# A change to a kernel

A Trainium2 kernel in raw Bass. Each change is traced through the code before it is run; then its result is given, and at the end why.

## The inputs

From the reference program:

~~~python
D_MODEL = 2048
BATCH = 1
SEQ = 128
DEPTH = 4
DEC_BATCH = 1
DEC_SEQ = 256
PAST_LEN = 128
GRID_W = 64
N_MIXERS = 3
N_A = (DEPTH + 2) // 3
N_B = (DEPTH + 1) // 3
N_C = DEPTH // 3
NORM_EPS = 1e-6
MLA_HEADS = 16
QK_NOPE = 128
QK_ROPE = 64
V_HEAD = 128
KV_LORA = 512
MLA_WIDTH = MLA_HEADS * V_HEAD
MLA_NQ = MLA_HEADS * (QK_NOPE + QK_ROPE)
MLA_IN = MLA_NQ + KV_LORA + QK_ROPE + MLA_WIDTH
ROPE_BASE = 10000.0
Q_BLOCK = 128
S5_WIDTH = D_MODEL
S5_GROUP = 16
S5_GROUPS = S5_WIDTH // S5_GROUP
S5_STATE = 64
DT_MIN = 1e-3
DT_MAX = 1e-1
GLA_HEADS = 4
GLA_DK = D_MODEL // 2 // GLA_HEADS
GLA_DV = D_MODEL // GLA_HEADS
GATE_RANK = 16
GATE_NORM = 16.0
GLA_CHUNK = 64
GLA_NK = GLA_HEADS * GLA_DK
GLA_NV = GLA_HEADS * GLA_DV
GLA_IN = 2 * GLA_NK + 2 * GLA_NV + 2 * GATE_RANK
kernel_name = "hybrid_diffusion_mla_s5_gla_step"
~~~

## The kernel

This version passes the check below. Parts that the changes do not touch are left out, as marked.

~~~python
from contextlib import ExitStack
import numpy as np
import concourse.bass as bass
from concourse import mybir
ALU = mybir.AluOpType
ACT = mybir.ActivationFunctionType
AX = mybir.AxisListType
F32 = mybir.dt.float32
U32 = mybir.dt.uint32
F32R = mybir.dt.float32r
P = 128
D = 2048
KT = D // P
CTX, LAT, PAST = 128, 256, 128
TOK = CTX + LAT
# ... lines 16 to 20 left out
GC = 512
# ... lines 22 to 26 left out
SG, SC, SN, ST = 128, 16, 64, 8
SCH = TOK // ST
# ... lines 29 to 38 left out
HB, SLICE = 16, 752
# ... lines 40 to 43 left out
    half = ROPE // 2
# ... lines 45 to 91 left out
def summed_sets(layers):
    def chunks(name, first, end):
        per = chunks_of(name)
        return [(name, n // per, n % per) for n in range(first, end)]
    gla = {("qa2", 0): (2, 2, 2, 2), ("ka2", 0): (2, 2, 2, 2), ("va2", 0): (2, 2, 0, 0), ("r1_2", 0): (3, 3, 3, 3),
           ("qb2", 0): (3, 3, 3, 3), ("kb2", 0): (3, 3, 3, 3), ("vb2", 0): (3, 3, 2, 0)}
    def evenly(groups, keys):
        n = 16 * len(groups)
        return groups, [keys[i * len(keys) // n] for i in range(n)]
# ... lines 101 to 107 stand in the diff
             (12928, 13632, 13448, 12928)),
            evenly(range(40, 44), chunks("out2", 2, 14)) + (out_place,),
            evenly(range(44, 48), chunks("q3", 1, 31)) + ((9216, 9728, 10240, 9216),)]
SILU_PLACED = {0: 0, 1: 1, 2: 2, 3: 3, 4: 4, 6: 5, 7: 6}
def dense_order(layers):
    return [(name, g, s) for name, groups, _ in layer_jobs(layers) for g in range(groups) for s in range(chunks_of(name))]
def summed_steps(layers):
    steps, loads, dense = {}, {}, dense_order(layers)
    for groups, keys, _ in summed_sets(layers):
        for n, a in enumerate(groups):
            for k in range(16):
                key = keys[16 * n + k]
                steps.setdefault(key, []).append((a, k))
                if k % 4 == 0:
                    loads.setdefault(dense[dense.index(key) + 1], []).append((a, k // 4))
    return steps, loads
def ring_order(layers):
    after_, loads = ada_after(layers), summed_steps(layers)[1]
    ring = [("ada", a, s) for a in range(ADA_START) for s in range(4)]
    for key in dense_order(layers):
        ring.append(key)
        if key[:2] in after_:
            ring.append(("ada", after_[key[:2]], key[2]))
# ... lines 131 to 141 stand in the diff
        def sb(name, shape, dt=F32):
            return ctx.enter_context(nc.sbuf_tensor(name, shape, dt))
        def sem(name):
            return ctx.enter_context(nc.semaphore(name))
        raw = sb("raw", [P, 4, 4, GC])
        with nc.sbuf_tensor("w_hi", [P, 2, 4, GC], F32R) as w_hi, nc.sbuf_tensor("w_lo", [P, 2, 4, GC], F32R) as w_lo:
            pass
        mrow = sb("mrow", [P, 8 * 2 * GC])
# ... lines 150 to 165 left out
        SETS = summed_sets(layers)
# ... lines 167 to 186 left out
        banks = [ctx.enter_context(nc.psum_tensor(f"bank{i}", [P, 512], F32)) for i in range(8)]
# ... lines 188 to 191 left out
        ada_summed = sem("ada_summed")
# ... lines 193 to 195 left out
        lo_ready = sem("lo_ready")
# ... lines 197 to 200 left out
        bank_taken = [sem(f"bank_taken{m}") for m in range(4)]
# ... lines 202 to 214 left out
            def at(self, name):
                assert stage_names[self.n] == name, (stage_names[self.n], name)
                self.eng.drain().then_inc(stage_done, 1)
                self.n += 1
                self.eng.wait_ge(stage_done, 3 * self.n)
        def chunk(name, g, s):
            return DENSE[name, g, s]
        def taken_before(name, g, m):
            return sum(m in banks_of(*k) for k in groups_[:groups_.index((name, g))])
# ... lines 224 to 226 left out
        def chunk_summed(eng, n):
            name, g, s = dense[n]
            if not banks_used(name):
                eng.wait_ge(kv_ready, 4 * sum(not banks_used(k[0]) for k in dense[:n + 1]))
            elif s == chunks_of(name) - 1:
                eng.wait_ge(sums_ready, SUMS[name, g] + banks_used(name))
            else:
                eng.wait_ge(chunk_used, sum(k[2] < chunks_of(k[0]) - 1 and banks_used(k[0]) > 0 for k in dense[:n + 1]))
        def raw_of(name, g, s):
            return raw[:, RING[name, g, s] % 4, :, :]
        def all_tiles(slot, cols):
            return slot.rearrange("p k n -> p (k n)")[:, 0:KT * cols].rearrange("p (k n) -> p k n", n=cols)
        def load_chunk(sp, name, g, s, src, cols):
            r = RING[name, g, s]
            if r >= 4:
                before, n, q = ring[r - 4]
                if before == "ada" and n >= ADA_TENSOR:
                    sp.wait_ge(ada_summed, sums_before(n) + 8 * (q + 1))
                elif before == "ada":
                    sp.wait_ge(ada_used, 4 * n + q + 1)
                else:
                    sp.wait_ge(lo_ready, chunk(before, n, q) + 1)
# ... lines 249 to 263 left out
        def load_job(sp, name, groups, weight, col0, cols=GC):
            load_parts(sp, name, weight, col0, cols, 0, 4 * groups)
        def load_parts(sp, name, weight, col0, cols, first, end):
            wv = weight.rearrange("(s k p) n -> s p k n", k=4, p=P)
            for n in range(first, end):
                g, s = n // 4, n % 4
                load_part(sp, name, g, s, wv[s, :, :, col0 + g * cols:col0 + (g + 1) * cols], cols)
        def tile_sums(pe, name, g, s, n_tile, tiles, cols=GC, bank_wait=None, halves_of_w=("hi", "lo")):
# ... lines 272 to 274 left out
            if "hi" in halves_of_w and s == 0 and m < 4 and taken_before(name, g, m):
                pe.wait_ge(bank_taken[m], taken_before(name, g, m))
# ... lines 277 to 294 left out
        def group_sums(pe, name, g, tiles, cols=GC, bank_wait=None, between=None, ahead=None, inputs=None, summed=0, tile_done=None):
            for s in range(chunks_of(name)):
                in_two = s < chunks_of(name) - 1
                pe.wait_ge(hi_ready, chunk(name, g, s) + 1)
                if inputs:
                    pe.wait_ge(h_lo_ready, h_quarter(inputs, s))
# ... lines 301 to 303 left out
                pe.wait_ge(lo_ready, chunk(name, g, s) + 1)
# ... lines 305 to 312 left out
                if s == 0 and inputs and bank_wait:
# ... lines 314 to 321 left out
        def glr_sums(pe, l):
            name, width = f"glr{l}", 4 * GRANK
            pe.wait_ge(lo_ready, chunk(name, 0, 0) + 1)
            slot = chunk(name, 0, 0) % 2
            hi, lo = (all_tiles(w[:, slot, :, :], width) for w in (w_hi, w_lo))
            pe.wait_ge(bank_taken[3], taken_before(name, 0, 3))
            first_banks(l)(3)
            for q in range(4):
                pe.wait_ge(h_lo_ready, h_quarter(f"norm{l}", q))
# ... lines 331 to 335 left out
        def sums_before(a):
            return 32 * (a - ADA_TENSOR) + SET_OF[a]
# ... lines 338 to 361 left out
        def pe_ada_take(pe, f):
            groups, _, places = SETS[f]
            pe.wait_ge(ada_summed, sums_before(groups[-1]) + 33)
# ... lines 365 to 376 left out
        def dve_ada_step(a, k):
# ... lines 378 to 389 left out
            for o in (2 * (k % 4), 2 * (k % 4) + 1):
                kk, c = ((0, 0), (1, 0), (0, 1), (2, 0), (1, 1), (3, 0), (2, 1), (3, 1))[o]
                done = sums_before(a) + 8 * s + o
                if done > (o != 1):
                    nc.vector.wait_ge(ada_summed, done - (o != 1))
                got = raw_of("ada", a, s)[:, kk, :]
                at = 8 * (a - SETS[f][0][0]) + 2 * s + c
                nc.vector.scalar_tensor_tensor(out=got if c else products_of(f), in0=got, scalar=1.0, in1=banks[4 + c][:, :], op0=ALU.mult,
                                               op1=ALU.mult, accum_out=sums_of(f)[:, kk, at:at + 1]).then_inc(ada_summed, 1)
            if k == 15 and a == SETS[f][0][-1]:
                nc.vector.drain().then_inc(ada_summed, 1)
# ... lines 401 to 409 left out
        def pool_silu(pool, r):
            c0, c1, _, _ = SETS[[f for f in SILU_PLACED if SILU_PLACED[f] == r][0]][2]
            to = view(c0, 2, c1 - c0)[:, :, 0:GC]
            for q in range(4):
                nc.gpsimd.dma_start(to[32 * q:32 * q + 32, :, :],
                                    silu_dram[:, q * GC:(q + 1) * GC].unsqueeze(0).broadcast_to([32, 2, GC])).then_inc(silu_in, 16)
# ... lines 416 to 440 left out
        def split_chunk(eng, name, g, s):
# ... lines 442 to 465 left out
            elif eng == "pool":
                nc.gpsimd.wait_ge(hi_ready, n + 1)
                nc.gpsimd.wait_ge(lo_ready, n)
                for part in parts:
                    dst, src_ = pick(w_lo, *part)
                    nc.gpsimd.tensor_tensor(dst, src_, pick(w_hi, *part)[0], ALU.subtract).then_inc(lo_ready, 1)
            else:
                nc.vector.wait_ge(hi_ready, n + 1)
                if by_pool(n - 1):
                    nc.vector.wait_ge(lo_ready, n)
# ... lines 476 to 478 left out
                nc.vector.drain().then_inc(lo_ready, 1)
# ... lines 480 to 492 left out
        def stream(eng, name, write=None, between=None, ahead=None):
            groups = [j[1] for j in jobs if j[0] == name][0]
            for g in range(groups):
                for s in range(1, chunks_of(name) + 1):
                    if ahead:
                        ahead(g, s)
                    steps = SUM_STEPS.get((name, g, s - 1), []) if eng == "dve" else []
                    early = 1 if steps and steps[0][1] % 4 else 0
                    for a, k in steps[:early]:
                        dve_ada_step(a, k)
                    if (g, s) == (0, 1) and (name in SPLIT_IN_NORM or name in SPLIT_IN_ATTENTION):
                        pass
                    elif s < chunks_of(name):
                        if not (eng == "dve" and by_pool(chunk(name, g, s))):
                            split_chunk(eng, name, g, s)
                    else:
                        split_next(eng, name, g)
                    if s == 1 and eng == "act" and (name, g - 1) in ADA_AFTER:
                        act_ada(ADA_AFTER[name, g - 1])
                    for a, k in steps[early:]:
                        dve_ada_step(a, k)
                    if between:
                        between(g, s)
                if write:
                    write(g)
            if eng == "act" and (name, groups - 1) in ADA_AFTER:
                act_ada(ADA_AFTER[name, groups - 1])
        def bank_ready(eng, name, g, m):
            eng.wait_ge(sums_ready, SUMS[name, g] + m + 1)
        def bank_free(eng, m):
            eng.drain().then_inc(bank_taken[m], 1)
# ... lines 524 to 528 left out
        def split_h(eng, quarters=range(4), h32=h32):
# ... lines 530 to 538 left out
        def act_copy(out, in_):
# ... lines 540 to 545 left out
        def vec(name, at=0, n=16):
# ... lines 547 to 622 left out
        def pe_program(pe):
            st = Stages(nc.tensor)
# ... lines 625 to 658 left out
        def pe_norm(pe, l):
# ... lines 660 to 670 left out
            for t in range(NT) if l != layers[0] else ():
                pe.wait_ge(diag_ready, NT * (parked(l) - 1) + t + 1)
                if t == 0:
                    for k in (3, 4, 5, 6, 7, 11, 12, 13, 14, 15):
                        turn(k, t)
                    for m in banks_of(f"out{l - 1}", 3):
                        pe.wait_ge(bank_taken[m], taken_before(f"out{l - 1}", 3, m) + 1)
# ... lines 678 to 694 left out
        def pe_turn_gates(pe, l):
            if l % 3 == 2:
                pe.wait_ge(bank_taken[3], taken_before(f"out{l}", 1, 3))
            pe.wait_ge(gates_ready, 2 * parked(l) - 1)
            nc.tensor.transpose(gates_turned_at(l), G_small.rearrange("p c k -> p (c k)"), ident[:, :]).then_inc(gates_turned, 1)
        def pe_out(pe, l):
# ... lines 701 to 703 left out
            def bank_wait(g):
                def second(m):
                    pe.wait_ge(bank_taken[0], taken_before(f"out{l}", 2, 0))
# ... lines 707 to 710 left out
            for g in range(4):
                def between(s, g=g):
# ... lines 713 to 722 left out
        def pe_mla(pe, st, l):
# ... lines 724 to 731 left out
            def between(g):
                return (lambda s: pe_s5_between(pe, 4 * g + s)) if l == 0 else None
            for g in range(8):
                group_sums(pe, f"q{l}", g, [P] * 3, bank_wait=first_banks(l) if g == 0 else None, between=between(g), ahead=ahead(g),
                           inputs=f"norm{l}" if g == 0 else None)
# ... lines 737 to 773 left out
        def act_keys(act, l, n):
# ... lines 775 to 779 left out
            if 5 <= n < 9:
                act.wait_ge(kv_turned, 4 * nth(l) + n - 4)
                act_copy(ckvT[:, n - 5, :], banks[6 + (n - 5) % 2][:, :]).then_inc(kv_turned_copied, 1)
# ... lines 783 to 830 left out
        def copy_piece(eng, l, pair, j):
            unit, copy = {"act": (nc.scalar, act_copy), "dve": (nc.vector, nc.vector.tensor_copy)}[eng]
# ... lines 833 to 842 left out
        def pe_attention(pe, st, l):
            base = 16 * nth(l)
            def piece(pair, j):
                n = 2 * base + 4 * pair + j
                if j == 0:
                    pe.wait_ge(lo_ready, chunk(f"ukv{l}", pair // 4, pair % 4) + 1)
# ... lines 849 to 905 left out
            def first_output(n_tile):
                if n_tile == 0:
                    pe.wait_ge(lo_ready, chunk(f"out{l}", 0, 0) + 1)
                    pe.wait_ge(h_lo_ready, h_quarter(f"mix{l}", 0))
# ... lines 910 to 934 left out
        def act_program(act):
            st = Stages(nc.scalar)
# ... lines 937 to 981 left out
        def act_out(act, l):
# ... lines 983 to 1004 left out
            def between(g, s):
# ... lines 1006 to 1009 left out
        def act_mla(act, st, l):
# ... lines 1011 to 1029 left out
            def ckv_write(g):
                if l == 0:
# ... lines 1032 to 1034 left out
                    act.wait_ge(s5_k_stored, 16 * ST * HB)
# ... lines 1036 to 1043 left out
            def gate_write(g):
                if (l, g) == (0, 3):
                    act.wait_ge(ada_summed, sums_before(19) + 33)
# ... lines 1047 to 1052 left out
            def between(g, s):
                act_keys(act, l, 4 * g + s - 1)
                if (g, s) == (3, 4):
                    chunk_summed(nc.scalar, chunk(f"gate{l}", 3, 2))
                    for kt in range(4):
                        act_copy(ckv_hi[:, kt, :], ckvT[:, kt, :]).then_inc(ckv_hi_ready, 1)
# ... lines 1059 to 1096 left out
        def dve_program(dve):
            st = Stages(nc.vector)
# ... lines 1099 to 1161 left out
        def dve_out(dve, l):
            v, n = nc.vector, parked(l) - 1
            def between(g, s):
# ... lines 1165 to 1178 left out
            def write(g):
                if g == 0:
                    dve.wait_ge(gates_moved, 16 * 2 * (n + 1))
                for t in range(NT):
# ... lines 1183 to 1186 left out
                    if bank < 4:
                        tt.then_inc(bank_taken[bank], 1)
# ... lines 1189 to 1205 left out
        def dve_mla(dve, st, l):
# ... lines 1207 to 1225 left out
            def between(g, s):
# ... lines 1227 to 1288 left out
            dve.wait_ge(h_lo_ready, h_quarter(f"mix{l}", 1))
# ... lines 1290 to 1344 left out
        def pe_gla(pe, st, l):
# ... lines 1346 to 1369 left out
            def turning(h):
                def between(s):
# ... lines 1372 to 1376 left out
            group_sums(pe, f"qa{l}", 0, [P] * 4, bank_wait=first_banks(l), between=qa_between)
# ... lines 1378 to 1383 left out
            group_sums(pe, f"r1_{l}", 0, [P] * 4, bank_wait=after_unit(1), between=turning(0))
# ... lines 1385 to 1391 left out
            group_sums(pe, f"r3_{l}", 0, [P] * 4, bank_wait=after_unit(3), between=turning(2))
# ... lines 1393 to 1406 left out
        def pe_unit(pe, l, h):
# ... lines 1408 to 1437 left out
            pe.wait_ge(bank_taken[3], taken_before(group, 0, 3))
# ... lines 1439 to 1442 left out
            for t in range(1, NT):
                pe.wait_ge(bank_taken[t], taken_before(group, 0, t))
# ... lines 1445 to 1459 left out
            pe.wait_ge(bank_taken[0], taken_before(group, 0, 0))
# ... lines 1461 to 1465 left out
        def act_gla(act, st, l):
# ... lines 1467 to 1482 left out
            def r_write(h):
                def write(g):
                    for m in range(4):
# ... lines 1486 to 1488 left out
                        nc.scalar.drain().then_inc(bank_taken[m], 1)
# ... lines 1490 to 1509 left out
            def head_decays(h, group):
                def between(g, s):
# ... lines 1512 to 1547 left out
        def act_unit(act, h):
# ... lines 1549 to 1555 left out
            act_copy(g_kdT, banks[3][:, :].rearrange("p (d n) -> p d n", d=2)).then_inc(g_kd_copied, 1)
            for d, to in enumerate((6, 3)):
                act.wait_ge(g_sc_ready, 4 * h + 2 * d + 1)
                act_copy(g_s[d][:, 0, :], banks[to][:, :]).then_inc(g_sc_act, 1)
# ... lines 1560 to 1565 left out
        def dve_gla(dve, st, l):
# ... lines 1567 to 1661 left out
            def gate(h, half):
# ... lines 1663 to 1752 left out
        def fetch_x(pool, l):
            pool.wait_ge(h_lo_ready, h_quarter(f"mix{l}", 3))
# ... lines 1755 to 1759 left out
            for t, n in enumerate(X_BACK):
                if l != layers[-1]:
                    pool_splits(f"out{l}", X_BACK[t - 1] if t else 3 + (l != 1), n)
                else:
                    pool.wait_ge(lo_ready, chunk(f"out{l}", n // 4, n % 4) + 1)
# ... lines 1765 to 1776 left out
        def pool_gla(pool, l):
            pool.wait_ge(h_lo_ready, h_quarter(f"norm{l}", 3))
# ... lines 1779 to 1798 left out
        hT_words = scratch[:, 0:6144]
# ... lines 1800 to 1851 left out
        wbt_dram = nc.dram_tensor("s5_in_dram", (16, P, 2048), F32, kind="Internal").ap()
        ca_dram = nc.dram_tensor("s5_out_dram", (HB, P, 2, 2, 4, 128), F32, kind="Internal").ap()
        k_dram = nc.dram_tensor("s5_k_dram", (HB, ST, SC, 8, 128), F32, kind="Internal").ap()
# ... lines 1855 to 1899 left out
        def take_b(eng, copy, f):
# ... lines 1901 to 1903 left out
            for d in range(2):
                to = bcp[:, :, 128 * d + 64 * r:128 * d + 64 * r + 64].rearrange("p b (g q) -> p b g q", q=SC)[:, :, :, q:q + 4]
                cp = copy(to.rearrange("p b g a -> p a b g"), got[:, :, d, :, :])
# ... lines 1907 to 1915 left out
        def act_s5_fills(act, a):
            for f in FILL_AFTER[a]:
# ... lines 1918 to 1925 left out
                else:
                    take_b(act, act_copy, f).then_inc(fill_taken["act"], 1)
        def dve_s5_fills(dve):
            v = nc.vector
            for f in range(FILL_POW, FILL_B):
# ... lines 1931 to 1940 left out
                for d in range(2):
                    for at, n in ((POWERS_IN, 7), (POWERS_OUT, 8)):
# ... lines 1943 to 1947 left out
                        cp = v.tensor_copy(to, got[:, 0:m, d, :, :])
                cp.then_inc(fill_taken["dve"], 1)
# ... lines 1950 to 2147 left out
        def act_s5_in_firsts(act, hb):
# ... lines 2149 to 2153 left out
            for d in range(2):
                cp = act_copy(wb[:, d, :, :, 112 - 112 * d:128 - 112 * d].rearrange("p r g q -> p (r g) q"),
                              bc[hb % 2][:, 128 * d:128 * d + 128].rearrange("p (a q) -> p a q", q=SC))
            cp.then_inc(s5_w_ready, 1)
        def act_s5_out_firsts(act, hb):
            if hb >= 2:
                act.wait_ge(s5_ca_stored[hb % 2], 16 * 2 * (hb // 2))
            for d in range(2):
                for r in range(2):
                    at = 256 + 128 * d + 64 * r
                    cp = nc.scalar.activation(ca[hb % 2][:, d, r, :, 128 * d:128 * d + SC],
                                              bc[hb % 2][:, at:at + 64].rearrange("p (g q) -> p g q", g=4), ACT.Copy,
                                              scale=-1.0 if r else 1.0)
            cp.then_inc(s5_c_ready, 1)
        def act_s5_blocks(act, hb):
            act.wait_ge(bc_in[hb % 2], 16 * (hb // 2 + 1))
            act.wait_ge(s5_w_ready, 2 * (hb + 1))
            for g2 in range(2):
                rows = slice(64 * g2, 64 * g2 + 64)
                cp = act_copy(bd.rearrange("p d r g n -> p (d r g) n")[rows, :, 16 * g2:16 * g2 + 16],
                              bc[hb % 2][rows, 0:256].rearrange("p (a q) -> p a q", q=SC))
            cp.then_inc(s5_bd_ready, 1)
        def act_s5_kernels(act, hb):
            act.wait_ge(s5_k_ready, hb + 1)
            if hb:
                act.wait_ge(s5_k_stored, 16 * ST * hb)
# ... lines 2180 to 2201 left out
        def pool_s5_prepare(pool):
            for hb in range(HB):
# ... lines 2204 to 2214 left out
                nc.gpsimd.dma_start(wbt_dram[hb], wbt[wbt_of(hb)].rearrange("p g h c n -> p (g h c n)")).then_inc(s5_w_stored[wbt_of(hb)], 16)
# ... lines 2216 to 2218 left out
            pool.wait_ge(s5_k_stored, 16 * ST * HB)
# ... lines 2220 to 2226 left out
        hs = [view(at, 50, 2, 2, 32) for at in (6400, 0)]
        s5_gateT = view(0, KT, TOK)
        s5_uT = view(6144, KT, TOK)
        SCE = SCH + 2
        s5_u = view(12800, SG, SCE)
        s5_z = view(12800, KT, TOK)
        s5_gate_back = view(6400, KT, TOK)
        scan_t = view(19200, 2, 2, 2, 64)
# ... lines 2235 to 2265 stand in the diff
        y_copied = sem("y_copied")
        y_turned = sem("y_turned")
        y_taken = sem("y_taken")
        state_moved = sem("state_moved")
        state_stored = sem("state_stored")
        def pool_s5(pool, l):
            pool.wait_ge(h_lo_ready, h_quarter(f"norm{l}", 3))
            nc.gpsimd.dma_start(st_rows, w["state_s5"].rearrange("a b d (g h) n r -> (a b d g) (h n r)", h=2))\
                .then_inc(h0_in, 16)
            nc.gpsimd.memset(s5_u[:, :, SCH:SCE], 0.0).then_inc(zeroed, 1)
            pool.wait_ge(zeroed, 2)
            for q in range(4):
# ... lines 2278 to 2283 left out
                for rows, col, tok in ((slice(112, 128), SCH, 0), (slice(0, 16), SCH + 1, CTX - 1)):
                    at = tok % ST * SCH + tok // ST
                    nc.gpsimd.dma_start(s5_u[rows, groups, col:col + 1],
                                        part[:, at:at + 1].rearrange("(g p) c -> p g c", p=SC),
                                        allow_slow_non_contiguous=True).then_inc(u_in, 16)
                for j in range(ST):
                    if j % 2 == 0:
                        pool.wait_ge(lo_ready, chunk(f"gate{l}" if q == 3 else f"u{l}", (q + 1) % 4, j // 2) + 1)
                    nc.gpsimd.dma_start(s5_u[16 * j:16 * j + 16, groups, 0:SCH],
                                        part[:, j * SCH:(j + 1) * SCH].rearrange("(g p) c -> p g c", p=SC))\
                        .then_inc(u_in, 16)
            for q in range(4):
                pool.wait_ge(gate_written, q + 1)
                if q == 3:
                    pool.wait_ge(gate_parked, 16 * 3)
                nc.gpsimd.dma_start(gate_dram[:, 4 * TOK * q:4 * TOK * (q + 1)].rearrange("p (a b) -> p a b", a=4),
                                    gate_quarter(l, q)).then_inc(gate_parked, 16)
            pool.wait_ge(gate_parked, 16 * 4)
# ... lines 2302 to 2306 left out
            nc.gpsimd.dma_start(outs[4].rearrange("a b d (g h) n r -> (a b d g) (h n r)", h=2), st_rows)\
                .then_inc(state_stored, 16)
            pool_splits(f"glu{l}", 2, 16)
            pool.wait_ge(state_stored, 16)
        def sp_s5_ahead(sp, l, n):
            if n == 0:
# ... lines 2313 to 2357 stand in the diff
        gate_written = sem("gate_written")
        half_in = [sem(f"half_in{n}") for n in range(2)]
        half_ready = [sem(f"half_ready{n}") for n in range(2)]
        half_taken = [sem("half_taken_act"), sem("half_taken_dve")]
# ... lines 2362 to 2373 stand in the diff
                    pe_turn_outputs(pe, l, k - 1)
            pe_turn_outputs(pe, l, 15)
            for half in range(2):
                for d in range(2):
                    for r in range(2):
                        at = 64 * d + 32 * half
                        mm = nc.tensor.matmul(banks[7][at:at + 32, r * P:(r + 1) * P], hs[half][:, 49 - d, d, r, :], ident[:, :],
                                              start=True, stop=True, skip_group_check=True)
            mm.then_inc(state_moved, 1)
            pe.wait_ge(y_taken, 15)
# ... lines 2384 to 2411 stand in the diff
                    w0 = (2 * gi + h) * 256 + (2 * d + r) * SN
                    mm = nc.tensor.matmul(bank[64 * h:64 * h + 64, at + r * SCE:at + (r + 1) * SCE],
# ... lines 2414 to 2436 stand in the diff
            for a in range(2):
                def out(b, h):
                    return banks[2 * (k % 2) + h][64 * b:64 * b + SCH, a * P:(a + 1) * P]
                for d in range(2):
                    for r in range(2):
                        for b in range(2):
                            for h in range(2):
                                rows, gi = slice(64 * h, 64 * h + 64), 2 * b + a
                                nc.tensor.matmul(out(b, h), hs[k // 8][rows, 0:SCH, d, r, 4 * (k % 8) + gi],
                                                 cak[k % 4][rows, d, r, gi, :], start=(d == 0 and r == 0), stop=False,
                                                 skip_group_check=True)
# ... lines 2448 to 2454 stand in the diff
            pe.wait_ge(y_copied, k + 1)
            if k >= 2:
                pe.wait_ge(y_taken, k - 1)
            for j in range(ST):
                for b in range(2):
                    rows = slice(64 * b, 64 * b + SCH)
                    mm = nc.tensor.matmul(banks[(4, 6)[k % 2]][64 * b:64 * b + 64, j * SCH:(j + 1) * SCH],
# ... lines 2462 to 2464 left out
        def act_s5(act, st, l):
            def u_write(g):
                for m in range(2):
                    bank_ready(nc.scalar, f"u{l}", g, m)
                    act_copy(s5_uT[:, 4 * g + m, :].rearrange("p (j c) -> p j c", j=ST),
                             banks[m][:, 0:TOK].rearrange("p (c j) -> p j c", j=ST))
                    bank_free(nc.scalar, m)
                nc.scalar.drain().then_inc(u_written_act, 1)
            stream("act", f"u{l}", u_write)
# ... lines 2474 to 2479 stand in the diff
                    bank_free(nc.scalar, m)
# ... lines 2481 to 2495 stand in the diff
                    act.wait_ge(y_turned, k - 1)
                for h in range(2):
                    cp = act_copy(y_cols(l, k % 2)[0:64 + SCH, :, :, h, :],
                                  banks[2 * (k % 2) + h][0:64 + SCH, 0:2 * P].rearrange("p (a j q) -> p j a q", a=2, j=ST))
                cp.then_inc(y_copied, 1)
# ... lines 2501 to 2523 left out
        def act_take_outputs(act, k):
            act.wait_ge(y_turned, k + 1)
            nc.scalar.activation(h32[:, k, :].rearrange("p (c j) -> p j c", j=ST),
                                 banks[(4, 6)[k % 2]][:, 0:TOK].rearrange("p (j c) -> p j c", j=ST), ACT.Gelu_apprx_tanh)\
                .then_inc(y_taken, 1)
        def take_half(eng, copy, half, k):
# ... lines 2530 to 2543 stand in the diff
            first_states = st_rows.rearrange("p (r d h g) -> p r d h g", r=2, d=2, h=2)
            for d, (zero, first) in enumerate(((0, 16), (15, 47))):
                v.memset(h_[:, zero, d, :, :], 0.0)
                v.tensor_copy(h_[:, first, d, :, :], first_states[:, :, d, half, :])
            v.drain()
        def dve_scan_steps(dve, half, steps):
            v = nc.vector
            h_ = hs[half]
            for s in steps:
                segs = 2 if s < 15 else 1
                if segs == 2:
                    cur, nxt = zip((slice(s, s + 17, 16), slice(s + 1, s + 18, 16)),
                                   (slice(15 - s, 48 - s, 32), slice(14 - s, 47 - s, 32)))
                else:
                    cur, nxt = zip((slice(16 + s, 17 + s), slice(17 + s, 18 + s)), (slice(47 - s, 48 - s), slice(46 - s, 47 - s)))
                for d in range(2):
                    if s:
                        dve.wait_ge(scan_moved, 6 * (31 * half + s - 1) + 4 + d + 1)
                    c_ = h_[:, cur[d], d, :, :].rearrange("p s r g -> p s (r g)")
                    v.tensor_tensor(scan_t[:, d, :, 0:segs, :], c_.unsqueeze(1).broadcast_to([P, 2, segs, 64]),
                                    a8[:, d, half, :, :, :].rearrange("p w r g -> p w (r g)").unsqueeze(2)
                                    .broadcast_to([P, 2, segs, 64]), ALU.mult).then_inc(scan_moved, 1)
                for d in range(2):
                    dve.wait_ge(scan_moved, 6 * (31 * half + s) + d + 1)
                    t = [scan_t[:, d, w, 0:segs, :].rearrange("p s (r g) -> p s r g", r=2) for w in range(2)]
                    v.tensor_tensor(t[0], t[0], t[1][:, :, ::-1, :], ALU.add).then_inc(scan_moved, 1)
                for d in range(2):
                    dve.wait_ge(scan_moved, 6 * (31 * half + s) + 2 + d + 1)
                    n_ = h_[:, nxt[d], d, :, :].rearrange("p s r g -> p s (r g)")
                    v.tensor_tensor(n_, n_, scan_t[:, d, 0, 0:segs, :], ALU.add).then_inc(scan_moved, 1)
        def dve_s5(dve, st, l):
            v = nc.vector
            def u_write(g):
                for m in range(2, 4):
                    bank_ready(v, f"u{l}", g, m)
                    v.tensor_copy(s5_uT[:, 4 * g + m, :].rearrange("p (j c) -> p j c", j=ST),
# ... lines 2580 to 2607 stand in the diff
            dve.wait_ge(gate_back, 16)
            for q in range(4):
                k = slice(4 * q, 4 * q + 4)
                dve.wait_ge(y_taken, 4 * q + 4)
# ... lines 2612 to 2669 left out
        def pool_mla(pool, l):
            j = l // 3
            pool.wait_ge(h_lo_ready, h_quarter(f"norm{l}", 3))
# ... lines 2673 to 2690 left out
            for q in range(2):
                k = slice(4 * q, 4 * q + 4)
                pool.wait_ge(h_hi_ready, h_quarter(f"mix{l}", q))
                nc.gpsimd.tensor_tensor(hT_lo[:, k, :], h32[:, k, :], hT_hi[:, k, :], ALU.subtract).then_inc(h_lo_ready, 1)
        def sp_program(sp):
# ... lines 2696 to 2698 left out
            for l in layers:
                j = l // 3
                if l % 3 == 0:
# ... lines 2702 to 2705 left out
                    load_job(sp, f"gate{l}", 4, w_in, NQ + LORA + ROPE)
                    uk = w["mla_w_ukv"][j].rearrange("(k p) n -> p k n", p=P)
                    for pair in range(8):
                        load_part(sp, f"ukv{l}", pair // 4, pair % 4, uk[:, :, pair * GC:(pair + 1) * GC], GC)
                    load_job(sp, f"out{l}", 4, w["mla_w_out"][j], 0)
                if l % 3 == 1:
                    load_job(sp, f"u{l}", 4, w["s5_w_in"][j], 0)
# ... lines 2713 to 2723 stand in the diff
                if l % 3 == 2:
                    w_in = w["gla_w_in"][j]
                    load_part(sp, f"glr{l}", 0, 0, w_in.rearrange("(k p) n -> p k n", p=P)[:, :, 2 * GH * GDK + 2 * D:], 2 * GRANK)
                    for pair, name in enumerate("ab"):
                        load_job(sp, f"q{name}{l}", 1, w_in, pair * GC)
                        load_job(sp, f"k{name}{l}", 1, w_in, GH * GDK + pair * GC)
                        load_job(sp, f"v{name}{l}", 2, w_in, 2 * GH * GDK + 2 * pair * GC)
# ... lines 2731 to 2764 left out
~~~

## The check

Each version is built for the chip and then run in the instruction-level simulator with its race detector on. The run must end, and the outputs must be finite and agree with the reference within bounds. A version can fail by a data race, a semaphore race, a deadlock, NaN or inf, wrong values, a read of memory that it has not written, or a refusal by the build. The simulator fills memory that was never written with NaN and refuses most reads of bytes that still belong to an earlier tile.

## Change 1, to the kernel above

~~~diff
--- before.py
+++ after.py
@@ -101,7 +101,7 @@
     out_place = (12928, 13632, 13448, 14144)
     return [evenly(range(16, 20), chunks("gate0", 0, 15)) + ((13824, 14336, 22144, 13824),),
             evenly(range(20, 24), chunks("out0", 2, 14)) + (out_place,),
-            evenly(range(24, 28), chunks("u1", 1, 16) + chunks("gate1", 0, 11)) + ((4608, 5120, 5632, 4608),),
+            evenly(range(24, 28), chunks("u1", 1, 16) + chunks("gate1", 0, 8)) + ((4608, 5120, 22528, 4608),),
             evenly(range(28, 32), chunks("glu1", 1, 15)) + ((19200, 19712, 20224, 19200),),
             evenly(range(32, 36), chunks("out1", 1, 14)) + (out_place,),
             (range(36, 40), [key + (s,) for key, counts in gla.items() for s in range(4) for _ in range(counts[s])],
@@ -131,11 +131,7 @@
         ring += [("ada", a, s) for a, s in loads.get(key, [])]
     return ring
 def stage_list(layers):
-    names = []
-    for l in layers:
-        if l % 3 == 1:
-            names.append(f"mix{l}.projected")
-    return names
+    return []
 def build(nc, ins, outs, consts, layers=range(DEPTH)):
     ctx = ExitStack()
     with ctx:
@@ -2235,31 +2231,27 @@
         st_rows = view(22272, 256)
         st_out = st_rows
         spare = view(20224, 2048)
-        SCAN_AHEAD = 4
-        wk = [spare] + [hT_words[:, n * 2048:(n + 1) * 2048] for n in range(3)]
+        SCAN_STEPS = (0, 4, 8, 12, 16, 21, 26, 31)
         cak = [v_.rearrange("p (d r g n) -> p d r g n", d=2, g=4, r=2)
                for v_ in (x_words[:, 0:2048], x_words[:, 2048:4096], x_words[:, 4096:6144], spare)]
         def other_slot(l, n):
             at = 4096 * (n // 2) + 2048 * (1 - chunk(f"glu{l}", 0, 0) % 2) + 1024 * (n % 2)
             return mrow[:, at:at + 1024]
-        def tk(l, n):
-            return other_slot(l, 1 + n).rearrange("p (g n) -> p g n", g=8)
+        def tk(l, k):
+            words = hT_words[:, 2560 + 1024 * k:3584 + 1024 * k] if k < 2 else other_slot(l, 1 + (k - 2) % 3)
+            return words.rearrange("p (g n) -> p g n", g=8)
         def y_cols(l, n):
             return other_slot(l, 0)[:, 512 * n:512 * n + 512].rearrange("p (j a h q) -> p j a h q", j=ST, a=2, h=2)
         def gate_quarter(l, q):
-            return s5_gateT[:, 4 * q:4 * q + 4, :] if q < 3 else raw_of(f"glu{l}", 0, 2)[:, :, 0:TOK]
+            return s5_gateT[:, 4 * q:4 * q + 4, :] if q < 2 else raw_of(f"glu{l}", 0, 2 * (q - 2))[:, :, 0:TOK]
         u_parked = sem("u_parked")
         gate_parked = sem("gate_parked")
         gate_back = sem("gate_back")
         u_in = sem("u_in")
         h0_in = sem("h0_in")
         h0_turned = sem("h0_turned")
-        wk_in = [sem(f"wk_in{n}") for n in range(4)]
         cak_in = [sem(f"cak_in{n}") for n in range(4)]
         tk_in = [sem(f"tk_in{n}") for n in range(3)]
-        s_ready = sem("s_ready")
-        fwd_taken = sem("fwd_taken")
-        bwd_taken = sem("bwd_taken")
         scan_moved = sem("scan_moved")
         scanned = sem("scanned")
         y_ready = sem("y_ready")
@@ -2313,45 +2305,42 @@
                 x_free(sp, l)
                 for n_ in range(2):
                     sp.wait_ge(s5_w_stored[n_], stored_from(n_))
-            if n == 0 or 3 <= n < 10:
-                k = max(n - 2, 0)
-                for half in range(2):
-                    if k:
-                        sp.wait_ge(half_ready[half], k)
-                    nc.sync.dma_start(spare[:, 1024 * half:1024 * half + 1024], wbt_dram[k][:, 1024 * half:1024 * half + 1024])\
-                        .then_inc(half_in[half], 16)
-            if n == 10:
-                for half in range(2):
-                    sp.wait_ge(half_ready[half], 8)
-                nc.sync.dma_start(wk[0], wbt_dram[8]).then_inc(wk_in[0], 16)
-        def sp_s5_behind(sp, l, k):
-            chunk_summed(nc.sync, chunk(f"gate{l}", 3, k - 8))
-            nc.sync.dma_start(wk[k % 4], wbt_dram[k]).then_inc(wk_in[k % 4], 16)
+            if n == 0 or n >= 2:
+                sp_load_in_weights(sp, max(n - 1, 0))
+        def sp_load_in_weights(sp, k):
+            for half in range(2):
+                if k:
+                    sp.wait_ge(half_ready[half], k)
+                nc.sync.dma_start(spare[:, 1024 * half:1024 * half + 1024], wbt_dram[k][:, 1024 * half:1024 * half + 1024])\
+                    .then_inc(half_in[half], 16)
         def sp_s5(sp, l):
-            def load_wk(k):
-                sp.wait_ge(s_ready, k - 11)
-                nc.sync.dma_start(wk[k % 4], wbt_dram[k]).then_inc(wk_in[k % 4], 16)
             def load_cak(k):
                 nc.sync.dma_start(cak[k % 4], ca_dram[k]).then_inc(cak_in[k % 4], 16)
             def load_tk(k):
-                nc.sync.dma_start(tk(l, k % 3), k_dram[k].rearrange("j p g n -> (j p) g n")).then_inc(tk_in[k % 3], 16)
+                nc.sync.dma_start(tk(l, k), k_dram[k].rearrange("j p g n -> (j p) g n")).then_inc(tk_in[k % 3], 16)
             sp.wait_ge(s5_k_stored, 16 * ST * HB)
             for n in range(2):
                 sp.wait_ge(s5_ca_stored[n], 16 * HB)
-            for k in range(12, 16):
-                load_wk(k)
+            sp.wait_ge(gate_parked, 16 * 3)
+            load_parts(sp, f"glu{l}", w["s5_w_glu"][l // 3], 0, GC, 0, 1)
+            sp_load_in_weights(sp, 15)
+            chunk_summed(nc.sync, chunk(f"gate{l}", 3, 2))
             for k in range(2):
                 load_cak(k)
                 load_tk(k)
+            chunk_summed(nc.sync, chunk(f"gate{l}", 3, 3))
             for k in range(2, 16):
                 if k == 3:
-                    sp.wait_ge(s_ready, 5)
+                    for half in range(2):
+                        sp.wait_ge(half_ready[half], 16)
                 if k >= 4:
                     sp.wait_ge(y_ready, k - 3)
                 load_cak(k)
-                if k >= 3:
+                if k >= 5:
                     sp.wait_ge(y_ready, k - 2)
                 load_tk(k)
+                if k == 3:
+                    load_parts(sp, f"glu{l}", w["s5_w_glu"][l // 3], 0, GC, 1, 2)
             sp.wait_ge(gate_parked, 16 * 4)
         u_written_act = sem("u_written_act")
         u_written_dve = sem("u_written_dve")
@@ -2362,12 +2351,9 @@
         def pe_s5(pe, st, l):
             for g in range(4):
                 group_sums(pe, f"u{l}", g, [P] * 4, bank_wait=first_banks(l) if g == 0 else None,
-                           inputs=f"norm{l}" if g == 0 else None)
+                           inputs=f"norm{l}" if g == 0 else None, between=pe_s5_first_states if g == 3 else None)
             for g in range(4):
                 group_sums(pe, f"gate{l}", g, [P] * 4, between=lambda s, g=g: pe_s5_states(pe, 4 * g + s))
-            st.at(f"mix{l}.projected")
-            for k in range(8, 16):
-                pe_contributions(pe, k)
             for k in range(16):
                 pe_outputs(pe, l, k)
                 if k:
@@ -2384,28 +2370,27 @@
             for g in range(4):
                 group_sums(pe, f"glu{l}", g, [P] * 4, inputs=f"y{l}" if g == 0 else None)
             pe_ada_take(pe, 3)
-        def pe_s5_states(pe, n):
-            if n == 0:
-                pe.wait_ge(h0_in, 16)
+        def pe_s5_first_states(s):
+            if s == 1:
+                nc.tensor.wait_ge(h0_in, 16)
                 for r in range(2):
                     mm = nc.tensor.transpose(banks[7][:, r * P:(r + 1) * P], st_rows[:, r::2], ident[:, :])
                 mm.then_inc(h0_turned, 1)
-            if n == 12:
+        def pe_s5_states(pe, k):
+            if k == 12:
                 pe_ada_take(pe, 2)
-            if 1 <= n < 9:
-                k = n - 1
-                if k % 4 == 0:
-                    pe.wait_ge(u_in, 16 * (ST + 2) * (k // 4 + 1))
-                for half in range(2):
-                    pe.wait_ge(half_in[half], 16 * (k + 1))
-                    if k:
-                        pe.wait_ge(half_taken[half], k)
-                    elif half:
-                        pe.wait_ge(h0_turned, 2)
-                    for gi in (2 * half, 2 * half + 1):
-                        for d in range(2):
-                            mm = pe_contribution(spare, banks[6 + half], (4 * d + 2 * (gi % 2)) * SCE, k, gi, d)
-                    mm.then_inc(half_ready[half], 1)
+            if k % 4 == 0:
+                pe.wait_ge(u_in, 16 * (ST + 2) * (k // 4 + 1))
+            for half in range(2):
+                pe.wait_ge(half_in[half], 16 * (k + 1))
+                if k:
+                    pe.wait_ge(half_taken[half], k)
+                elif half:
+                    pe.wait_ge(h0_turned, 2)
+                for gi in (2 * half, 2 * half + 1):
+                    for d in range(2):
+                        mm = pe_contribution(spare, banks[6 + half], (4 * d + 2 * (gi % 2)) * SCE, k, gi, d)
+                mm.then_inc(half_ready[half], 1)
         def pe_contribution(weights, bank, at, k, gi, d):
             for r in range(2):
                 for h in range(2):
@@ -2414,23 +2399,14 @@
                                           weights[:, w0:w0 + SN], s5_u[:, 8 * k + 2 * gi + h, :],
                                           start=True, stop=True, skip_group_check=True)
             return mm
-        def pe_contributions(pe, k):
-            pe.wait_ge(wk_in[k % 4], 16 * (k // 4 - 1))
-            if k >= 10:
-                pe.wait_ge(fwd_taken, k - 9)
-                pe.wait_ge(bwd_taken, k - 9)
-            elif k == 8:
-                pe.wait_ge(u_in, 16 * (ST + 2) * 4)
-            for gi in range(4):
-                for d in range(2):
-                    mm = pe_contribution(wk[k % 4], banks[2 * (k % 2) + d], 2 * gi * SCE, k, gi, d)
-            mm.then_inc(s_ready, 1)
         def pe_outputs(pe, l, k):
             pe.wait_ge(cak_in[k % 4], 16 * (k // 4 + 1))
             pe.wait_ge(tk_in[k % 3], 16 * (k // 3 + 1))
-            if k == 0:
-                pe.wait_ge(fwd_taken, 8)
-                pe.wait_ge(bwd_taken, 8)
+            if k < 2:
+                for m in (2 * k, 2 * k + 1):
+                    pe.wait_ge(bank_taken[m], taken_before(f"glu{l}", 0, m))
+            if k == 1:
+                pe.wait_ge(half_taken[0], 16)
             pe.wait_ge(scanned, 1 + k // 8)
             if k >= 2:
                 pe.wait_ge(y_copied, k - 1)
@@ -2448,7 +2424,7 @@
                 for h in range(2):
                     for b in range(2):
                         g = 2 * (2 * b + a) + h
-                        mm = nc.tensor.matmul(out(b, h), s5_u[:, 8 * k + g, 0:SCH], tk(l, k % 3)[:, g, :],
+                        mm = nc.tensor.matmul(out(b, h), s5_u[:, 8 * k + g, 0:SCH], tk(l, k)[:, g, :],
                                               start=False, stop=True, skip_group_check=True)
             mm.then_inc(y_ready, 1)
         def pe_turn_outputs(pe, l, k):
@@ -2474,6 +2450,8 @@
             def gate_write(g):
                 if g == 3:
                     act.wait_ge(ada_turned, set_taken(2))
+                if g == 2:
+                    act.wait_ge(lo_ready, chunk(f"gate{l}", 3, 0) + 1)
                 for m in range(4):
                     bank_ready(nc.scalar, f"gate{l}", g, m)
                     nc.scalar.activation(gate_quarter(l, g)[:, m, :], banks[m][:, 0:TOK], ACT.Silu)
@@ -2481,15 +2459,10 @@
                 nc.scalar.drain().then_inc(gate_written, 1)
             def states(g, s):
                 n = 4 * g + s
-                if 3 <= n < 11:
-                    take_half(act, act_copy, 0, n - 3)
+                if n >= 2:
+                    take_half(act, act_copy, 0, n - 2)
             stream("act", f"gate{l}", gate_write, states)
-            st.at(f"mix{l}.projected")
-            act.wait_ge(gate_parked, 16 * 3)
-            for k in range(8, 16):
-                act.wait_ge(s_ready, k - 7)
-                take_contributions(act_copy, k, 0).then_inc(fwd_taken, 1)
-                take_contributions(act_copy, k, 1).then_inc(bwd_taken, 1)
+            take_half(act, act_copy, 0, 15)
             for k in range(16):
                 act.wait_ge(y_ready, k + 1)
                 if k >= 2:
@@ -2530,14 +2503,15 @@
             eng.wait_ge(half_ready[half], k + 1)
             if k == 0:
                 eng.wait_ge(u_parked, 16 * 4)
+            if k == 8:
+                eng.wait_ge(gate_parked, 16 * 2)
+                eng.wait_ge(ada_summed, sums_before(SETS[2][0][-1]) + 33)
+            at = 4 * (k % 8) + 2 * half
             for d in range(2):
-                cp = copy(hs[0][:, 1 - d:50 - d, d, :, 4 * k + 2 * half:4 * k + 2 * half + 2].rearrange("p c r g -> p r c g"),
+                cp = copy(hs[k // 8][:, 1 - d:50 - d, d, :, at:at + 2].rearrange("p c r g -> p r c g"),
                           banks[6 + half][:, d * 4 * SCE:(d + 1) * 4 * SCE]
                           .rearrange("p (g r c) -> p r c g", g=2, r=2)[:, :, d:49 + d, :])
             cp.then_inc(half_taken[half], 1)
-        def take_contributions(copy, k, d):
-            return copy(hs[k // 8][:, 1 - d:50 - d, d, :, 4 * (k % 8):4 * (k % 8) + 4].rearrange("p c r g -> p r c g"),
-                        banks[2 * (k % 2) + d][:, 0:8 * SCE].rearrange("p (g r c) -> p r c g", g=4, r=2)[:, :, d:49 + d, :])
         def dve_scan_start(half):
             v = nc.vector
             h_ = hs[half]
@@ -2580,28 +2554,28 @@
                                   banks[m][:, 0:TOK].rearrange("p (c j) -> p j c", j=ST))
                     bank_free(v, m)
                 v.drain().then_inc(u_written_dve, 1)
-            stream("dve", f"u{l}", u_write)
+            def first_states(g, s):
+                if (g, s) == (3, 3):
+                    dve.wait_ge(h0_turned, 1)
+                    v.tensor_copy(st_rows, banks[7][:, 0:2 * P]).then_inc(h0_turned, 1)
+            stream("dve", f"u{l}", u_write, first_states)
             def states(g, s):
                 n = 4 * g + s
-                if n == 2:
-                    dve.wait_ge(h0_turned, 1)
-                    v.tensor_copy(st_rows, banks[7][:, 0:2 * P]).then_inc(h0_turned, 1)
-                if 3 <= n < 11:
-                    take_half(dve, v.tensor_copy, 1, n - 3)
-                if n == 11:
+                if n >= 2:
+                    take_half(dve, v.tensor_copy, 1, n - 2)
+                if n == 10:
                     dve.wait_ge(half_taken[0], 8)
                     dve.wait_ge(half_taken[1], 8)
                     dve_scan_start(0)
                 if n == 15:
                     dve_ada_take(2)
-                if n >= 11:
-                    dve_scan_steps(dve, 0, range(SCAN_AHEAD * (n - 11), SCAN_AHEAD * (n - 10)))
+                if n >= 10:
+                    dve_scan_steps(dve, 0, range(SCAN_STEPS[n - 10], SCAN_STEPS[n - 9]))
             stream("dve", f"gate{l}", None, states)
-            st.at(f"mix{l}.projected")
-            dve_scan_steps(dve, 0, range(SCAN_AHEAD * 6, 31))
             v.drain().then_inc(scanned, 1)
-            dve.wait_ge(fwd_taken, 8)
-            dve.wait_ge(bwd_taken, 8)
+            take_half(dve, v.tensor_copy, 1, 15)
+            dve.wait_ge(half_taken[0], 16)
+            dve.wait_ge(half_taken[1], 16)
             dve_scan_start(1)
             dve_scan_steps(dve, 1, range(31))
             v.drain().then_inc(scanned, 1)
@@ -2713,11 +2687,6 @@
                     for n in range(16):
                         load_parts(sp, f"gate{l}", w["s5_w_in"][j], D, GC, n, n + 1)
                         sp_s5_ahead(sp, l, n)
-                    sp_s5_behind(sp, l, 9)
-                    load_parts(sp, f"glu{l}", w["s5_w_glu"][j], 0, GC, 0, 1)
-                    sp_s5_behind(sp, l, 10)
-                    load_parts(sp, f"glu{l}", w["s5_w_glu"][j], 0, GC, 1, 2)
-                    sp_s5_behind(sp, l, 11)
                     sp_s5(sp, l)
                     load_parts(sp, f"glu{l}", w["s5_w_glu"][j], 0, GC, 2, 16)
                     load_job(sp, f"out{l}", 4, w["s5_w_out"][j], 0)
~~~

### Trace

1. Hunks in order.
 - `summed_sets`: set 2 takes its keys from `chunks("gate1", 0, 8)` instead of 11; its third place moves 5632 to 22528.
 - `stage_list`: returns `[]`; the three `st.at(f"mix{l}.projected")` calls go.
 - Buffers: `wk`, `wk_in`, `s_ready`, `fwd_taken`, `bwd_taken` removed; `tk` gets `hT_words[2560:4608]` for k<2; `gate_quarter` 2 and 3 become raw slots of glu chunks 0 and 2.
 - SP: `sp_load_in_weights` for k 0..15; glu chunk 0 loaded in `sp_s5`, chunk 1 at k==3.
 - PE: `pe_s5_first_states` between `u` group 3; `pe_s5_states` runs all k 0..15; `pe_outputs` gets new waits.
 - ACT/DVE: `gate_write` waits at g==2; `take_half` for n>=2 plus 15; scan steps retimed.

2. Half protocol counts. SP at n=0 loads k=0; n=1 nothing; n=2 loads k=1; n=15 loads k=14; `sp_load_in_weights(sp, 15)` loads the last. Each load k waits `half_ready[half] >= k`, which PE raises by its matmuls on k-1. PE at k waits `half_in >= 16*(k+1)` and `half_taken[half] >= k`. `take_half` at n-2 covers 0..13 for n=2..15, yet two are left: 14 and 15. With n = 4*g+s and s running 1 to 4 in `stream`, n runs 1..16, so n-2 runs 0..14, and the explicit call gives 15. Sixteen in all.

3. PE's `between` position: does s run 0..3 or 1..4? `pe_s5_states(pe, 4*g+s)` formerly used n==0 and k=n-1 up to 8, so s is 0..3 and k runs 0..15. `pe_s5_first_states` with s==1 in `u` group 3 is reached.

4. First states. PE waits `h0_in` 16, issued by Pool at the start of `pool_s5`, before u_in. PE transposes into bank 7, raising `h0_turned` to 1; DVE at (3,3) copies and raises it to 2; PE k=0 half 1 waits 2. Bank 7 had earlier users before layer 1; banks 4 to 7 hold `ada` step products (banks 4, 5) and layer turns (`pe_norm`). The previous version made the same write at gate n=0, after all of `u`. The norm's own reads of bank 7 must be complete for `h_lo_ready` quarters waited by `group_sums` with inputs at group 0, so those are done. Which bank the `ada` takes write is in omitted lines. The write to `st_rows` at words 22272..22527 follows the DMA and transpose. DVE's copy waits on `h0_turned` 1, so it is ordered.

5. Set 2's third place: 22528. Is it beyond `st_rows`, 22272+256 = 22528? Exactly adjacent. A place holds 512 words (`view(c0, 2, c1 - c0)[:, :, 0:GC]`, `products_of`), so it ends at 23040. Set 0 uses 22144 with 512, ending 22656, so the view reaches at least that far. Is the view at least 23040 words? The view's size is in omitted lines. Set 0's 13824/14336/22144 show no larger bound. Other occupants of 22528..23039 are unseen too. The old 5632..6143 lay in `s5_gateT`, behind quarter 2, which ended at 4607 (12*384=4608). Quarter 2 was 3072..4607 and now goes unused by the gate.

6. Why 5632 moved: `hs[1] = view(50 x 2 x 2 x 32)` at 0, 6400 words, covers 0..6399. Half 1 copies now begin in the gate job at k==8. `take_half` at k==8 waits `gate_parked >= 32` and `ada_summed >= sums_before(23)+33`. The first covers quarters 0 and 1 (words 0..3071); the second covers set 2's sums and drain. But set 2's 4608 and 5120 are places for products and silu and also `sums_of` at 22528? If places are (silu c0, silu c1, sums, products), products share c0 = 4608, and `view(c0, 2, c1-c0)` are the two silu copies. The third, 22528, is then the sums, which outlive the steps until taken. That fits: after `ada_summed` final, products are dead and only sums stay live, hence the move. Sums shape `sums_of(f)[:, kk, at:at+1]`, kk 0..3, at up to 8*3+2*3+1=31: 4*32=128 words. So 22528..22655, exactly set 0's limit 22144+512=22656 in size. Closed inside the known extent under that reading.

7. When does `ada_summed` reach that value against the k==8 wait? Keys: u1 chunks 1..15 (15) plus gate1 0..7 (8), 23 keys over 64 steps. Last step (23,15) key index 63*23//64=22: gate1 n=7, i.e. (1,3). DVE runs it in `stream` at (g=1,s=4), before `between` with n=8. DVE's `take_half` k=8 comes at n=10. So program order satisfies DVE; ACT waits at n=10 without holding DVE up to step n=8, since DVE needs `half_taken`? DVE at n=8 takes k=6, needing PE k=6 which needs `half_taken[0]` 6, satisfied by ACT's earlier calls. Old keys reached gate 10, which would have put step 23 at n=11, after the wait: hence the 8. 

8. `gate_parked >= 32` at n=10: Pool parks quarter 0 after `gate_written` 1, quarter 1 after 2. But Pool first runs all u transfers for q=0..3, waiting `lo_ready` up to chunk (gate, 0, 3). ACT writes gate group 0 in `gate_write(0)` after (0,4), group 1 after (1,4), n=8. At n=10 both are written. Fine. PE would need ACT for bank release of group 1. No cycle.

9. Ring timing for gate quarters. Quarter 2 goes to `raw_of(glu, 0, 0)`, quarter 3 to glu chunk 2's slot. `RING` places: after the last gate chunk (3,3), glu chunks 0,1,2 follow, with any ada entries between per `loads`. Set 3 (28..31) keys start at glu1 chunk 1, whose load is at the next dense chunk, glu 2; set 2's keys end earlier. `ada_after` may add. Assume r(gate 3,0)=R; glu 0 = R+4, the same slot as gate(3,0). So quarter 2 may be written once gate(3,0) is split: `act.wait_ge(lo_ready, chunk(gate,3,0)+1)`. It matches. Quarter 3 then goes to glu 2 = R+6, slot of gate(3,2), written in `gate_write(3)` after all splits? It is written after group 3's `bank_ready`, whose sums need all hi/lo splits; ordered. Old version did the same.

10. Does that wait at `gate_write(2)` deadlock? ACT runs `gate_write(2)` after (2,4). Splitting gate(3,0): `split_next` at (g,4) runs in the stream before write, on ACT, DVE and perhaps Pool. ACT's share precedes in program order. If Pool owns the chunk (`by_pool`), its `pool_splits` for gate is omitted; Pool in `pool_s5` sits at `gate_written` and does not split gate in the printed lines. DVE's at (2,4): DVE program: before it, n=11's `take_half` k=9 and scan steps. None wait for ACT's `gate_write(2)`; `half_taken[0] >= 8` at n=10 is met by ACT at n=9 (k=7). But the split of gate(3,0) needs w_hi/w_lo slot free, i.e. PE use of gate(2,2), which does not need `gate_write(2)`. PE between calls at k up to 10 need `half_taken >= k`: k=10 after group 2 chunk 2 wants ACT k=9, at ACT n=11. Fine. Closed.

11. Glu loads: SP waits `gate_parked >= 48` before loading glu chunk 0. Pool parks q=2 after `gate_written` 3, but in the loop for q==3 Pool waits `gate_parked` 48. 48 means quarters 0..2 parked, given at most three in flight before that wait. So glu 0 overwrites only parked data; `load_chunk` then adds the ring wait. Chunk 1's slot is gate(3,1), no gate data. Chunk 2 waits `gate_parked` 64 at the end of `sp_s5`. Closed.

12. SP order: glu 0 load waits quarter 2, which ACT writes after (2,4) at n=12; meanwhile SP has already loaded k=14 at n=15 of the gate loads: `half_ready >= 14`. But the gate(3,3) load precedes this; ring entry R+3 waits for the split of R-1 = gate(2,3) or an ada. `sp_s5_ahead(n=15)` waits k=13's matmuls on PE, in group 3 chunk 1, which needs gate(3,1) loaded earlier. k=14 runs after chunk (3,2), k=15 after (3,3), all loaded before. No cycle.

13. Spare reuse: `cak[3] = spare`; SP at k==3 waits `half_ready[0..1] >= 16`, then loads. Correct. `cak[0..2]` are x_words; 0 and 1 are loaded behind `chunk_summed(gate, 3, 2)`, 2 behind `chunk_summed(gate, 3, 3)`. `tk` for k 0,1: hT_words[2560:4608]; hT holds the norm inputs used by gate sums. `chunk_summed(gate, 3, 2)` is waited before these. What is hT's layout? hT_words = scratch[0:6144], KT*TOK=16*384=6144, so k-tile row occupies 384 words; chunk s=3 uses tiles 12..15, words 4608..6143; chunks 0..2 use 0..4607. So 2560..4607 is dead after chunk (3,2). It ends exactly at 4608. Is hT_words the hi half or the lo half? The old `wk[1..3]` freed 2048-word pieces behind chunks 3,1.. (k=9 after chunk (3,1)?), at words 0..2047 with chunks 0 and 1 dead; consistent.

14. `chunk_summed` for s=2 waits `chunk_used`, raised by PE after the chunk. cak 0/1 do not overlap. For k==2, `tk` is `other_slot(l, 1)`, after `chunk_summed(gate,3,3)` via `sums_ready`. other_slot picks mrow slot `1 - chunk(glu,0,0)%2`, the slot of gate(3,3). glu(0,0) is split into the other slot; glu(0,1), needing this one, is loaded at k==3 but must not be split until outputs end. PE reads glu only after `pe_s5` outputs; the glu 1 split happens in the glu stream or `split_next`. Same region previously.

15. `tk` reuse: k=2,3,4 use slots 1,2,3; k=5 reuses slot 1 and waits `y_ready >= 3`, i.e. outputs of k=2 done. Right. `tk_in[k%3]` counts: k=3 uses tk_in[0] with no wait on `y_ready`! k=0 and k=3 both increment tk_in[0]; PE at k=0 waits 16. At k=3 there is no y_ready wait (`if k >= 5`), so DMAs k=0 and k=3 may be in flight together on one semaphore. 

16. Test it: PE waits `tk_in[0] >= 16*(0//3+1)=16` at k=0. SP between load_tk(0) and load_tk(3): waits `chunk_summed`, then at k==3 `half_ready >= 16`; none imply load_tk(0) done. At k=4 `y_ready >= 1` precedes load_tk(4), which implies outputs 0 only, so tk(1)'s DMA, tk_in[1], is not proved complete; PE k=1 waits 16 while load 4 could supply increments. The DMA page says intermediate increments of two DMAs on one semaphore may mix, so 16 can be met by parts of each. PE's wait for 16 can be met by different increments: a semaphore race. Could `half_ready >= 16` order tk(0)? PE reaches it before any `pe_outputs`, so no. In the previous form k>=3 waited `y_ready >= k-2`, so load 3 followed output 0.

17. `cak_in[k%4]`: load 4 waits `y_ready >= 1`, after PE consumed cak 0. Sound. `wk_in` removal leaves no orphan waits. Bank 0..3 in `pe_outputs` k<2 wait `bank_taken`. Bank 6 at k==1 waits `half_taken[0] >= 16` for `pe_turn_outputs` into bank 6; bank 4's prior use in `ada` sums ended with set 2, taken at k=12. Bank 7's `state_moved` follows `scanned`. Closed.

18. Weighing: data placement, banks and scan ordering hold where printed; the third place and unseen sizes are unproved. The `tk_in` pair is structural: two unordered DMAs on one semaphore with a wait of 16 between them, and a detector that checks ordering rather than timing will meet it on every schedule. The forecast is a semaphore race at `tk_in[0]`, first seen when load 3 is issued while PE's wait for 16 at k=0 is not ordered before it.

Verdict before the run: it fails with a semaphore race (chance of passing: 14 in 100).

### Result

The version failed with a semaphore race.

~~~text
SemaphoreRace: SP (I-28163) increments semaphore 229:tk_in0 from 16 to 32 and is not ordered after PE (I-7586)'s wait for it >= 16, which can be met by SP (I-28154) (incremented it to 16) and also by this update: on hardware the wait may pass after either.
~~~

## Trying a fix

Steps 15 and 16 found it. In the message, SP (I-28163) is `load_tk(3)`, taking `tk_in0` from 16 to 32; SP (I-28154) is `load_tk(0)`; PE (I-7586) is the wait for 16 at k=0. Step 16's pair `load_tk(1)`, `load_tk(4)` is the same slip. Five tiles need five semaphores.

~~~diff
--- before.py
+++ after.py
@@ -2252,5 +2252,5 @@
         h0_turned = sem("h0_turned")
         cak_in = [sem(f"cak_in{n}") for n in range(4)]
-        tk_in = [sem(f"tk_in{n}") for n in range(3)]
+        tk_in = [sem(f"tk_in{n}") for n in range(5)]
         scan_moved = sem("scan_moved")
         scanned = sem("scanned")
@@ -2318,5 +2318,5 @@
                 nc.sync.dma_start(cak[k % 4], ca_dram[k]).then_inc(cak_in[k % 4], 16)
             def load_tk(k):
-                nc.sync.dma_start(tk(l, k), k_dram[k].rearrange("j p g n -> (j p) g n")).then_inc(tk_in[k % 3], 16)
+                nc.sync.dma_start(tk(l, k), k_dram[k].rearrange("j p g n -> (j p) g n")).then_inc(tk_in[k % 5], 16)
             sp.wait_ge(s5_k_stored, 16 * ST * HB)
             for n in range(2):
@@ -2402,5 +2402,5 @@
         def pe_outputs(pe, l, k):
             pe.wait_ge(cak_in[k % 4], 16 * (k // 4 + 1))
-            pe.wait_ge(tk_in[k % 3], 16 * (k // 3 + 1))
+            pe.wait_ge(tk_in[k % 5], 16 * (k // 5 + 1))
             if k < 2:
                 for m in (2 * k, 2 * k + 1):
~~~

Loads 0 to 4 each get their own semaphore. Load k from 5 on waits `y_ready >= k - 2`, so it follows output k-5 and PE's wait there. Load 15 brings `tk_in[0]` to 64, which is what PE awaits. Two semaphores are added where the change removed seven, so that limit is not strained. Buffers and early loads stay as they are. The risk left is a second fault, in placement or in ordering once given by the removed stage. Chance of passing: 80 in 100.

The patched version passed the check.

The run confirms that five semaphores, counted by `k % 5`, close the race; the patched version was not run on a chip. This cures the fault without an added wait: load k from 5 on already follows output k-5. The try's sentence "Five tiles need five semaphores" asks for too much. Load 4 already waits for `y_ready >= 1`, so it follows PE's wait at k=0, and four semaphores counted by `k % 4` would be ordered too (not run). It gives up no early load and no placement, only two semaphores. The doubled pair on `tk_in[1]` is mended too, though the run did not test that pair alone.

## Why change 1 failed

The message names the race, and the rule behind it is this: between two DMAs on one semaphore, an increment of the second that a wait for the first does not count is safe only when ordered after that wait or after the increments it counted. The DMA page of the Trainium skill adds that early increments of a second DMA can fill a count of 16 before the first has landed. Before the change, `if k >= 3:` with `y_ready >= k - 2` protected the same `% 3`. Without it, PE on a chip could read stale `tk` words (not run).

The trace in hindsight. Steps 15 and 16 decided it, and their second pair is real too.

Step 6 is false: "exactly set 0's limit 22144+512=22656". Under its own reading the third place is sums of 128 words, so set 0 ends at 22272 and proves nothing up to 22655. Step 5's 512 words for the third place are false too: `out_place` leaves only 184 words from 13448 to 13632. Steps 6 and 7 misnumber set 2, which is `range(24, 28)`: its last tensor is 27, so the wait is for `sums_before(27) + 33` and the last step is (27, 15), not 23; the key arithmetic of step 7 is unaffected.

In step 3 the old k ended at 7, not 8 (`1 <= n < 9`), and in step 4 banks 4 and 5 are not the `ada` products: the printed `scalar_tensor_tensor` reads them as `in1`.

Steps 5 and 6 also rest on left-out lines for the place's size and use, and step 9 assumes ring positions. The patched version keeps 22528 and these placements, which settles those doubts for the simulator only.

To carry over. When buffers gain places so that a reuse wait can start later, recheck every completion semaphore indexed by the old modulus: where the consumer waits for the first of two DMAs alone, they may share one only if the second's increments are ordered after that wait, or after the increments which that wait counted.
